# A change to a kernel

A Trainium2 kernel in Tile for eight cores. Each change is traced through the code before it is run; then its result is given, and at the end why.

## The inputs

From the reference program:

~~~python
D_MODEL = 1024
BATCH = 1
SEQ = 256
DEPTH = 2
GRID_W = 64
CTX_LEN = 256
RMS_EPS = 1e-6
N_MOD = 9
D_FF = 2816
POOL_WINDOWS = (2, 4, 8, 16)
POOL_GROUPS = len(POOL_WINDOWS)
POOL_DIM = D_MODEL // 2
POOL_GROUP_DIM = POOL_DIM // POOL_GROUPS
MLA_HEADS = D_MODEL // 128
QK_NOPE_DIM = 64
QK_ROPE_DIM = 32
QK_HEAD_DIM = QK_NOPE_DIM + QK_ROPE_DIM
V_HEAD_DIM = 64
Q_LORA_RANK = 768
KV_LORA_RANK = 256
ROPE_AXIS_DIM = QK_ROPE_DIM // 2
ROPE_THETA = 10000.0
ATTN_SCALE = 1.0 / math.sqrt(QK_HEAD_DIM)
QBLOCK = 128
AB_IN_DIM = POOL_DIM + Q_LORA_RANK + KV_LORA_RANK + QK_ROPE_DIM
AB_OUT_DIM = POOL_DIM + MLA_HEADS * V_HEAD_DIM
CONV_DIM = D_MODEL
CONV_WIDTH = 3
N_EVEN = (DEPTH + 1) // 2
N_ODD = DEPTH // 2
kernel_name = 'hybrid_pool_mla_shortconv_dit_block'
_drawn_inputs = setup_float32
def setup_float32(seed: int = 0) -> dict:
    key = jax.random.key(0)
    ks = jax.random.split(key, 24)
    def nrm(k, shape, scale):
        return jax.random.normal(k, shape, jnp.float32) * scale
    D, F = D_MODEL, D_FF
    return {
        'x': nrm(ks[0], (BATCH, SEQ, D), 1.0),
        'c': nrm(ks[1], (BATCH, D), 1.0),
        'ctx': nrm(ks[2], (BATCH, CTX_LEN, D), 1.0),
        'c_ctx': nrm(ks[3], (D,), 1.0),
        'norm_g': 1.0 + nrm(ks[4], (DEPTH, 3, D), 0.02),
        'w_mod': nrm(ks[5], (DEPTH, D, N_MOD * D), 0.5 * D ** -0.5),
        'b_mod': nrm(ks[6], (DEPTH, N_MOD * D), 0.02),
        'ffn_w_gate': nrm(ks[7], (DEPTH, 2, D, F), D ** -0.5),
        'ffn_w_up': nrm(ks[8], (DEPTH, 2, D, F), D ** -0.5),
        'ffn_w_down': nrm(ks[9], (DEPTH, 2, F, D), F ** -0.5),
        'ab_w_in': nrm(ks[10], (N_EVEN, D, AB_IN_DIM), D ** -0.5),
        'pool_w': nrm(ks[11], (N_EVEN, POOL_GROUPS, POOL_GROUP_DIM, POOL_GROUP_DIM), POOL_GROUP_DIM ** -0.5),
        'pool_scale': 1.0 + nrm(ks[12], (N_EVEN, POOL_DIM), 0.1),
        'q_norm_g': 1.0 + nrm(ks[13], (N_EVEN, Q_LORA_RANK), 0.02),
        'w_uq': nrm(ks[14], (N_EVEN, Q_LORA_RANK, MLA_HEADS * QK_HEAD_DIM), Q_LORA_RANK ** -0.5),
        'kv_norm_g': 1.0 + nrm(ks[15], (N_EVEN, KV_LORA_RANK), 0.02),
        'w_ukv': nrm(ks[16], (N_EVEN, KV_LORA_RANK, MLA_HEADS * (QK_NOPE_DIM + V_HEAD_DIM)), KV_LORA_RANK ** -0.5),
        'ab_w_out': nrm(ks[17], (N_EVEN, AB_OUT_DIM, D), AB_OUT_DIM ** -0.5),
        'conv_w_in': nrm(ks[18], (N_ODD, D, 3 * CONV_DIM), D ** -0.5),
        'conv_w': nrm(ks[19], (N_ODD, CONV_WIDTH, CONV_DIM), CONV_WIDTH ** -0.5),
        'conv_w_out': nrm(ks[20], (N_ODD, CONV_DIM, D), CONV_DIM ** -0.5),
        'final_norm_g': 1.0 + nrm(ks[21], (D,), 0.02),
    }
def setup_float32(seed=0):
    import zlib
    import numpy as np
    out = dict(_drawn_inputs(seed))
    spreads = {}
    factors = {'ctx': 4.654,
     'norm_g': 3.898,
     'q_norm_g': 8.0,
     'w_uq': 2.669,
     'kv_norm_g': 8.0,
     'final_norm_g': 2.765}
    for name, (base, spread) in spreads.items():
        noise = np.random.default_rng([zlib.crc32(name.encode()), seed]).standard_normal(out[name].shape)
        drawn = base * np.exp(spread * noise) if base else spread * noise
        out[name] = __import__('jax').numpy.asarray(drawn.astype(out[name].dtype))
    for name, factor in factors.items():
        out[name] = (out[name] * factor).astype(out[name].dtype)
    return out
def setup_inputs():
    return {k: jnp.asarray(v).astype(jnp.bfloat16) for k, v in setup_float32(0).items()}
~~~

## The kernel

This version passes the check below. Parts that the changes do not touch are left out, as marked.

~~~python
import math
import numpy as np
import ml_dtypes
from concourse import mybir
import concourse.bass as bass
BF = mybir.dt.bfloat16
FH = mybir.dt.float16
F32 = mybir.dt.float32
I32 = mybir.dt.int32
AF = mybir.ActivationFunctionType
ALU = mybir.AluOpType
AX = mybir.AxisListType
GROUPS = [list(range(8))]
ALL = ("core_a", "core_b", "hbm")
EPS = 1e-6
SCALE = 1.0 / math.sqrt(96.0)
FB = 2
W1, W2, WM = 16, 8, 12
T = 16
def input_shard_spec():
    return {
        "x": (None, ALL, None),
# ... lines 23 to 36 left out
def _perm():
    return np.array([32 * R + 16 * h + t for h in range(2) for R in range(8) for t in range(T)])
def _rope():
    tok = np.arange(256)
    f = np.power(np.float32(10000.0), -np.arange(0, 16, 2, dtype=np.float32) / np.float32(16))
    ar = (tok // 64)[:, None].astype(np.float32) * f
    ac = (tok % 64)[:, None].astype(np.float32) * f
    cos = np.concatenate([np.cos(ar), np.cos(ar), np.cos(ac), np.cos(ac)], 1)
    sin = np.concatenate([np.sin(ar), np.sin(ar), np.sin(ac), np.sin(ac)], 1)
    return cos.astype(np.float32), sin.astype(np.float32)
# ... lines 47 to 59 left out
def kernel(tc, ins, outs):
    E = mybir.EngineType
    with tc.manual_schedule(engines={E.PE, E.DVE, E.Activation, E.Pool, E.SP}):
        _body(tc, ins, outs)
def _body(tc, ins, outs):
    nc = tc.nc
    out = outs[0]
    P = 128
# ... lines 68 to 71 left out
    two = np.tile(np.eye(32), (2, 2))
    sel_d = nc.inline_tensor(np.concatenate([np.tile(np.eye(T), (8, 1)), np.concatenate([two, 0 * two], 0)], 1).astype(bf), name="c_sel")
# ... lines 74 to 78 left out
    with tc.sbuf_pool(name="sb", bufs=1) as sb, tc.psum_pool(name="ps", bufs=1) as pp:
        V, A, TE, G = nc.vector, nc.scalar, nc.tensor, nc.gpsimd
        def tile(shape, dt, name):
            return sb.tile(list(shape), dt, name=name)
        def rot(shape, dt, name, bufs=2):
            return sb.tile(list(shape), dt, name=name, tag=name, bufs=bufs)
        def ptile(shape, dt, tag):
            return pp.tile(list(shape), dt, name="ps_" + tag, tag=tag, bufs=2 if tag in "gu" else 1)
        def after(dma, ins_):
            tc.add_manual_dep(dma.ins, ins_.ins.name, mybir.DependencyInfo(mybir.DependencyClass.Sync, mybir.DependencyReason.DATA), reason="pace")
        shared = []
        def rtile(shape, dt, name):
            t = tile(shape, dt, name)
            shared.append(t)
            return t
        NMOD = (32, 64, 24, 24, 24, 24)
        r_mod = [rtile([P, 8, n], F32, f"r_mod{i}") for i, n in enumerate(NMOD)]
        NU, NR = 14, 14
# ... lines 97 to 117 left out
        A.dma_start(out=cc2[:, 1:2], in_=ins["c_ctx"][:].rearrange("(p o) -> p o", o=1))
# ... lines 119 to 122 left out
        def load_mod(w, l, k, c0, c1, step=1024):
            for c in range(c0, c1, step):
                nc.sync.dma_start(out=w[:, c:c + step], in_=ins["w_mod"][l, :, k * 3072 + c:k * 3072 + c + step])
        ident = tile([P, P], BF, "ident")
        A.activation(out=junk[:, 1:2], in_=junk[:, 0:1], func=AF.Silu)
        A.dma_start(out=ident[:], in_=ident_d[:, :])
# ... lines 129 to 134 left out
        A.activation(out=scf[:], in_=cc2[:], func=AF.Silu)
# ... lines 136 to 197 left out
        with tc.collective(replica_groups=GROUPS, shared_outs=[t[:] for t in shared], sems=nsem) as cc:
            sems = iter(cc.sems)
            def gather(dst, src, pattern, **sizes):
                s = next(sems)
                inc = cc.remote_dma_broadcast_einops(dst, src, remote_sem=s, repeat=pattern, sizes=sizes)
                cc.wait_inc(s, inc, acquire=[dst])
            def scatter(dst, src, pattern, **sizes):
                s = next(sems)
                inc = cc.remote_dma_broadcast_einops(dst, src, remote_sem=s, rearrange=pattern, sizes=sizes)
                cc.wait_inc(s, inc, acquire=[dst])
            iu, ip = iter(r_u), iter(r_p)
            FC = ((0, 128), (1, 128), (2, 96))
            t3 = lambda ap: ap.rearrange("p (r t) -> p r t", t=T)
            def bc8(ap, n=T):
                return ap.unsqueeze(2).to_broadcast([P, 8, n])
# ... lines 213 to 217 left out
            def mod_mm(idx, w, at, cols, j0, j1, tag="u", defer=False):
                n = (j1 - j0) * cols
                pm = ptile([P, 2 * n], F32, tag)
                for j in range(j0, j1):
                    o = 2 * cols * (j - j0)
                    TE.matmul(pm[:, o:o + 2 * cols], w[:, j * P:(j + 1) * P], scv[:, 0:2 * cols], start=True, stop=True)
                f = lambda: V.tensor_reduce(out=msend[idx][:, at // 2:at // 2 + n], in_=pm[:].rearrange("p (n w) -> p n w", w=2), axis=AX.X, op=ALU.add)
                return f if defer else f()
            def mod_send(idx):
                gather(r_mod[idx][:], msend[idx][:], "R p f -> S p R f")
            def mod_sum(idx):
                md = tile([P, NMOD[idx]], F32, f"modsum{idx}")
                V.tensor_reduce(out=md[:], in_=r_mod[idx][:].rearrange("p r f -> p f r"), axis=AX.X, op=ALU.add)
                return md
            bT, last = {}, {}
            SH, GS, GT = {}, {}, {}
            def ss_coef(key, l, k, m):
                mb = tile([P, 16], F32, "mb" + "%d%d%s" % key)
                V.tensor_tensor(out=mb[:], in0=m, in1=bT[l][:, k * 24:k * 24 + 16], op=ALU.add)
                gs = tile([P, 8], F32, "gs" + "%d%d%s" % key)
                V.scalar_tensor_tensor(out=gs[:], in0=mb[:, 8:16], scalar=1.0, in1=ng(l, k), op0=ALU.add, op1=ALU.mult)
                GS[key], SH[key] = gs[:], mb[:, 0:8]
            def gate_coef(key, l, k, m, mul):
                g2 = tile([P, 8], F32, "gt" + "%d%d%s" % key)
                V.tensor_tensor(out=g2[:], in0=m, in1=bT[l][:, k * 24 + 16:k * 24 + 24], op=ALU.add)
                if mul != 1.0:
                    V.tensor_scalar(out=g2[:], in0=g2[:], scalar1=mul, scalar2=None, op0=ALU.mult)
                GT[key] = g2[:]
# ... lines 246 to 260 left out
            def square(h):
                sq = rot([P, 8, T], BF, "sq", 4)
                V.tensor_tensor(out=sq[:], in0=h[:], in1=h[:], op=ALU.mult)
                return sq
            def mean_sq(sq):
                pms = ptile([P, T], F32, "st")
                TE.matmul(pms[:], epsl[:, 0:P], epsl[:, P:P + T], start=True, stop=False)
                for c in range(8):
                    TE.matmul(pms[:], ones[:], sq[:, c, :], start=False, stop=(c == 7))
                return pms
            def mean_sq2(sq):
                pms = ptile([P, 2 * T], F32, "st")
                TE.matmul(pms[:], epsl[:, 0:P], epsl[:, P:P + 2 * T], start=True, stop=False)
                for c in range(8):
                    TE.matmul(pms[:], ones[:], sq[:, c, :, :].rearrange("p a t -> p (a t)"), start=False, stop=(c == 7))
                return pms[:, 0:T], pms[:, T:2 * T]
            def stats(h):
                return mean_sq(square(h))
            def rs_b(rs):
                return rs[:].unsqueeze(1).to_broadcast([P, 8, T])
            def scaled(h, key):
                hg = rot([P, 8, T], F32, "hn", 4)
                V.tensor_tensor(out=hg[:], in0=h[:], in1=bc8(GS[key]), op=ALU.mult)
                return hg
            def norm_tail(*jobs, mid=None):
                normed(*((hg[:], hg, pms) for hg, pms, key in jobs), mid=mid)
                us = rot([P, len(jobs), 8, T], FH, "us%d" % len(jobs), 4 if len(jobs) == 1 else 1)
                for i, (hg, pms, key) in enumerate(jobs):
                    V.tensor_tensor(out=us[:, i], in0=hg[:], in1=bc8(SH[key]), op=ALU.add)
                last["own"] = us
                out = [send_u(us[:, i]) for i in range(len(jobs))]
                return out if len(jobs) > 1 else out[0]
            def norm_own(hg, pms, key, out):
                normed((hg[:], hg, pms))
                V.tensor_tensor(out=out, in0=hg[:], in1=bc8(SH[key]), op=ALU.add)
# ... lines 296 to 310 left out
            def send_u(us):
                d = next(iu)
                gather(d[:].rearrange("p r c t -> p r (c t)"), us.rearrange("p c t -> p (c t)"), "R p f -> S p R f")
                return d
            def sum_up(d):
                y = ptile([P, 8, T], F32, "y")
                for c in range(8):
                    TE.matmul(y[:, c, :], d[c // 4][:, (c % 4) * P:(c % 4 + 1) * P], sel[:, 0:T], start=True, stop=True)
                return y
            def update(h, d, gkey, y=None):
                y = sum_up(d) if y is None else y
                tmp = rot([P, 8, T], F32, "tmp")
                i = V.tensor_tensor(out=tmp[:], in0=y[:], in1=bc8(GT[gkey]), op=ALU.mult)
                V.tensor_tensor(out=h[:], in0=h[:], in1=tmp[:], op=ALU.add)
                return i
            def down(pairs, n, tag="o"):
                po = ptile([P, 512], F32, "o%d" % n if tag == "o" else tag)
                for i, (a, b) in enumerate(pairs):
                    TE.matmul(po[:], a, b[:, n * 512:(n + 1) * 512], start=(i == 0), stop=(i == len(pairs) - 1))
                return po
            def push(po, n, d, eng):
                pt = rot([P, 512], FH, "part%d" % n)
                i = (A.copy if eng is A else V.tensor_copy)(out=pt[:], in_=po[:])
                scatter(d[n][:], pt[:], "R (S t) f -> S (R t) f", t=T)
                last["push"] = i
            class Half:
                def __init__(self, u, w, tag="y"):
                    self.tag = tag
                    self.u, (self.wg, self.wu, self.wd) = u, w
                    self.sg = rot([P, 3, P], F32, "sg")
                    self.hh = rot([P, 3, P], FH, "hh")
                def mm(self, ps, w, ch, m):
                    for k in range(8):
                        TE.matmul(t3(ps), w[:, k, ch * P:ch * P + m], self.u[:, :, k, :], start=(k == 0), stop=(k == 7))
                def g(self, a=0, b=3):
                    if a == 0:
                        self.pg = ptile([P, 3, P], F32, "g")
                    for ch, m in FC[a:b]:
                        self.mm(self.pg[0:m, ch, :], self.wg, ch, m)
                    if b == 3:
                        A.activation(out=self.sg[:, 0:2, :], in_=self.pg[:, 0:2, :], func=AF.Silu)
                        A.activation(out=self.sg[0:96, 2, :], in_=self.pg[0:96, 2, :], func=AF.Silu)
                def up(self):
                    self.up_mm(0)
                    self.up_mm(1)
                    self.up_hh()
                    self.up_mm(2)
                def up_mm(self, ch):
                    if ch == 0:
                        self.pu = ptile([P, 2, P], F32, "u")
                    if ch < 2:
                        self.mm(self.pu[:, ch, :], self.wu, ch, P)
                        return
                    pv = ptile([96, P], F32, self.tag)
                    self.mm(pv[:], self.wu, 2, 96)
                    V.scalar_tensor_tensor(out=self.hh[0:96, 2, :], in0=pv[:], scalar=1.0 / 16, in1=self.sg[0:96, 2, :],
                                           op0=ALU.mult, op1=ALU.mult)
                def up_hh(self):
                    V.scalar_tensor_tensor(out=self.hh[:, 0:2, :], in0=self.pu[:], scalar=1.0 / 16, in1=self.sg[:, 0:2, :],
                                           op0=ALU.mult, op1=ALU.mult)
                def down(self, d):
                    for n in range(2):
                        push(down([(self.hh[0:m, ch, :], self.wd[0:m, ch, :]) for ch, m in FC], n), n, d, A)
                def down_both(self, d):
                    po = [ptile([P, 512], F32, "o%d" % n) for n in range(2)]
                    for n, ch in ((0, 0), (0, 1), (1, 0), (0, 2), (1, 1), (1, 2)):
                        m = FC[ch][1]
                        TE.matmul(po[n][:], self.hh[0:m, ch, :], self.wd[0:m, ch, n * 512:(n + 1) * 512], start=(ch == 0), stop=(ch == 2))
                        if ch == 2:
                            push(po[n], n, d, A)
            def warm(n, tag="g", w=P):
                d = ptile([P, 512], F32, tag)
                for _ in range(n):
                    TE.matmul(d[:, 0:w], ones[:], warmer[:, 0:w], start=True, stop=True)
# ... lines 385 to 402 left out
            def mod0(j0, j1):
                for j in range(j0, j1):
                    TE.matmul(pm[:].rearrange("p a b c -> p (a b c)")[:, 4 * j:4 * j + 4], wm0[0][:, j * P:(j + 1) * P], scv[:, 0:4], start=True, stop=True)
# ... lines 406 to 427 left out
            def sum0(s, si):
                V.tensor_reduce(out=m0[s][:], in_=r_mod[0][:].rearrange("p r (f a) -> p a f r", a=2)[:, si], axis=AX.X, op=ALU.add)
# ... lines 430 to 447 left out
            H = {n: Half(u0[n], w_a0, "o1") for n, s in order}
# ... lines 449 to 470 left out
            def coefs1(s, si):
                gate_coef((0, 0, s), 0, 0, m1v[:, 0:8, si], 8.0)
                ss_coef((0, 1, s), 0, 1, m1v[:, 8:24, si])
# ... lines 474 to 516 left out
            class KV:
                def __init__(self, i):
                    self.i, self.n = i, 2 * T
                    self.pz = ptile([P, 4, 2 * T], F32, "g")
                def z(self, u):
                    a, b = ((0, 64), (32, 96))[self.i]
                    rows = (slice(0, 64), slice(64, 128))[self.i]
                    for c in range(2):
                        for k in range(8):
                            TE.matmul(t3(self.pz[:, c, :]), w_kv[:, k, c * P:(c + 1) * P], u[:, :, k, :], start=(k == 0), stop=(k == 7))
                    for k in range(8):
                        TE.matmul(t3(self.pz[rows, 2, :]), wkr[:, k, a:b], u[:, :, k, :], start=(k == 0), stop=(k == 7))
                def zev(self):
                    n = self.n
                    self.sq = tile([P, 2, n], BF, f"kvsq{self.i}")
                    A.activation(out=self.sq[:], in_=self.pz[:, 0:2, :], func=AF.Square)
                    self.hz = tile([P, 2, n], F32, f"kvhz{self.i}")
                    self.last = A.copy(out=self.hz[:], in_=self.pz[:, 0:2, :])
                    if self.i == 0:
                        self.kt = tile([64, n], FH, "kvkt")
                        V.tensor_tensor(out=self.kt[:], in0=self.pz[0:64, 2, :], in1=ktab[:], op=ALU.mult)
                    else:
                        A.copy(out=snd[self.i][64:128, 2, :], in_=self.pz[64:128, 2, :])
                def ss(self, tag):
                    n = self.n
                    self.ps = ptile([P, n], F32, tag)
                    TE.matmul(self.ps[:], epsl[:, 0:P], epsl[:, P:P + n], start=True, stop=False)
                    for c in range(2):
                        TE.matmul(self.ps[:], ones4[:], self.sq[:, c, :], start=False, stop=(c == 1))
                    if self.i == 0:
                        TE.matmul(self.pz[64:128, 3, :], sel[0:64, 16:80], self.kt[:], start=True, stop=True)
                        A.copy(out=snd[0][64:128, 2, :], in_=self.pz[64:128, 3, :])
                def norm(self, fill=()):
                    n = self.n
# ... lines 551 to 564 left out
                def keys(self, tag):
                    r, n, o = r_kv[self.i], self.n, 256 * self.i
                    pk = ptile([P, 8, n], F32, tag)
                    for c in range(3):
                        TE.matmul(pk[:], wk3[:, c, :], r[:, :, c, :], start=(c == 0), stop=(c == 2))
                    A.copy(out=kx[:, o:o + 8 * n], in_=pk[:].rearrange("p r t -> p (r t)"))
                def gap(self):
                    n = self.n
                    self.zv = tile([P, 2, 8, n], FH, f"kvzv{self.i}")
                    G.tensor_copy(out=self.zv[:], in_=r_kv[self.i][:, :, 0:2, :].rearrange("p r c t -> p c r t"))
                def vals(self, tag, copy):
                    n, o = self.n, 256 * self.i
                    nb, z = 8 * n // P, self.zv[:].rearrange("p c r t -> p c (r t)")
                    pv = ptile([P, nb, 64], F32, tag)
                    for b in range(nb):
                        for c in range(2):
                            TE.matmul(pv[:, b, :], z[:, c, b * P:(b + 1) * P], wv[:, c, :], start=(c == 0), stop=(c == 1))
                    copy(out=vt[:, o // P:o // P + nb, :], in_=pv[:])
            zp = tile([P, 2, P], FH, "zp")
            zw = tile([P, 2, 64], FH, "zw")
            def zq(h):
                pz = ptile([96, P], F32, "o%d" % h)
                for k in range(8):
                    TE.matmul(t3(pz[:]), w_q[:, k, :], uh[h][:, :, k, :], start=(k == 0), stop=(k == 7))
                zs = rot([96, P], FH, "zqs")
                A.copy(out=zs[:], in_=pz[:])
                gather(r_zq[h][:], zs[:], "R p f -> S p R f")
                sq = rot([96, P], BF, "sqq")
                A.activation(out=sq[:], in_=pz[:], func=AF.Square)
                return sq
            sss = tile([P, 2], F32, "sss")
            def ssq(*sq):
                ps = ptile([P, 2], F32, "st")
                for h in range(2):
                    TE.matmul(ps[:, h:h + 1], sq[h][:], ones4[0:96, 0:1], start=True, stop=True)
                return ps
            def ssq_send(ps):
                i = V.tensor_copy(out=sss[:], in_=ps[:])
                gather(r_ss[:], sss[:], "R p f -> S p R f")
                return i
            def pool_z(h):
                pz = ptile([P, P], F32, "u")
                for k in range(8):
                    TE.matmul(t3(pz[:]), w_pl[:, k, :], uh[h][:, :, k, :], start=(k == 0), stop=(k == 7))
                A.copy(out=zp[:, h, :], in_=pz[:])
            def pool_w():
                pw = ptile([P, 2, 64], F32, "y")
                for h in range(2):
                    TE.matmul(pw[:, h, :], zp[:, h, :], wpool[:], start=True, stop=True)
                A.copy(out=zw[:], in_=pw[:])
            wm1 = [None] * 3
            wci = tile([P, 8, 3, P], BF, "wci")
            wco = tile([P, 1024], BF, "wco")
            def load_l1(k, n=384):
                wm1[k] = rot([P, 3072], BF, "wm", 3)
                for c in range(0, 3072, n):
                    yield nc.sync.dma_start(out=wm1[k][:, c:c + n], in_=ins["w_mod"][1, :, k * 3072 + c:k * 3072 + c + n])
            def load_more():
                for c in range(1152, 3072, 384):
                    yield nc.sync.dma_start(out=wm0[2][:, c:c + 384], in_=ins["w_mod"][0, :, 2 * 3072 + c:2 * 3072 + c + 384])
                yield nc.sync.dma_start(out=wpool[:], in_=ins["pool_w"][0, 0])
                yield nc.sync.dma_start(out=band[:], in_=band_d[bass.ds(pid, 1), :, :, :].rearrange("o p h f -> (o p) h f"))
                yield nc.sync.dma_start(out=wo[0:64, :], in_=ins["ab_w_out"][0, bass.ds(pid * 64 + 512, 64), :])
                yield nc.sync.dma_start(out=wo[64:128, :], in_=ins["ab_w_out"][0, bass.ds(pid * 64, 64), :])
            def load_conv():
                n = 2
                for j in (1, 2, 0):
                    for k in range(0, 8, n):
                        yield nc.sync.dma_start(out=wci[:, k:k + n, j, :], in_=ins["conv_w_in"][0, k * P:(k + n) * P, bass.ds(pid * 128 + j * 1024, 128)]
                                                .rearrange("(k p) f -> p k f", p=P))
            def load_wco():
                for c in (0, 512):
                    yield nc.sync.dma_start(out=wco[:, c:c + 512], in_=ins["conv_w_out"][0, :, c:c + 512])
            def run(gen, n=99, gate=None):
                for i in range(n):
                    dma = next(gen, None)
                    if dma is None:
                        return
                    if gate is not None and i == 0:
                        after(dma, gate)
            sqA = zq(0)
            sqB = zq(1)
# ... lines 647 to 655 left out
            update(hT["gB"], rp["gB"], (0, 0, "g"), yg)
            run(load_more(), gate=ssq_send(ps_ss))
            w_b0, g_b0 = load_ffn(0, 1, pairs="u")
            run(g_b0)
            run(load_l1(0))
            sq, hg = square(hT["gB"]), scaled(hT["gB"], (0, 1, "g"))
            ycat = tile([P, 256], FH, "ycat")
            qx = tile([P, 256], FH, "qx")
            def q_of(h):
                pq = ptile([P, P], F32, "u")
                for c in range(8):
                    TE.matmul(pq[:], wq[:, c, :], r_zq[h][:, c, :], start=(c == 0), stop=(c == 7))
                return lambda: V.tensor_tensor(out=qx[:, h * P:(h + 1) * P], in0=pq[:], in1=qtab[:, h * P:(h + 1) * P], op=ALU.mult)
            KH = KV(0)
            KH.z(uo)
            KH.zev()
            stB = mean_sq(sq)
            q0 = q_of(0)
            KH.ss("y")
            q1 = q_of(1)
            norm_own(hg, stB, (0, 1, "g"), ug[:, 1])
            warm(5, "o0")
            KG = KV(1)
            KG.z(ug)
            KG.zev()
            KH.norm()
            def rs_q():
                x, y, r, q, z = (tile([P, 2], F32, "rq_" + n) for n in "xyrqz")
                return [z[:, 0:1], z[:, 1:2]], (
                    lambda: V.tensor_reduce(out=x[:], in_=r_ss[:].rearrange("p r h -> p h r"), axis=AX.X, op=ALU.add),
                    lambda: V.tensor_scalar(out=x[:], in0=x[:], scalar1=1.0 / 3.0 / SCALE / SCALE, scalar2=EPS / SCALE / SCALE, op0=ALU.mult, op1=ALU.add),
                    lambda: V.tensor_scalar(out=y[:].bitcast(I32), in0=x[:].bitcast(I32), scalar1=-0.5, scalar2=1594953728.0, op0=ALU.mult, op1=ALU.add),
                    lambda: V.tensor_tensor(out=r[:], in0=x[:], in1=y[:], op=ALU.mult),
                    lambda: V.tensor_tensor(out=r[:], in0=r[:], in1=y[:], op=ALU.mult),
                    lambda: V.scalar_tensor_tensor(out=q[:], in0=r[:], scalar=-2.2533052, in1=r[:], op0=ALU.add, op1=ALU.mult),
                    lambda: V.scalar_tensor_tensor(out=z[:], in0=q[:], scalar=2.2825189, in1=y[:], op0=ALU.add, op1=ALU.mult))
            s_ps, pr, ri, prT, mx = {}, {}, {}, {}, {}
            def scores(h):
                s_ps[h] = ptile([P, 512], F32, "g")
                TE.matmul(s_ps[h][:], qx[:, h * P:(h + 1) * P], kx[:], start=True, stop=True)
            def smax(h):
                mx[h] = tile([P, 1], F32, f"mx{h}")
                V.reduce_max(out=mx[h][:], in_=s_ps[h][:], axis=AX.X)
            def soft(h):
                nmx = tile([P, 1], F32, f"nmx{h}")
                V.scalar_tensor_tensor(out=nmx[:], in0=mx[h][:], scalar=-1.0, in1=rsq[h], op0=ALU.mult, op1=ALU.mult)
                pr[h] = tile([P, 512], FH, f"pr{h}")
                sm = tile([P, 1], F32, f"sm{h}")
                A.activation(out=pr[h][:], in_=s_ps[h][:], func=AF.Exp, bias=nmx[:], scale=rsq[h], accum_out=sm[:])
                ri[h] = (sm, tile([P, 1], F32, f"ri{h}"))
            def prob(h):
                V.reciprocal(out=ri[h][1][:], in_=ri[h][0][:])
                V.tensor_scalar(out=pr[h][:], in0=pr[h][:], scalar1=ri[h][1][:], scalar2=None, op0=ALU.mult)
                pT = ptile([P, 4, P], FH, "u")
                for j in range(4):
                    TE.transpose(pT[:, j, :], pr[h][:, j * P:(j + 1) * P], identh[:])
                return pT
            def prob_ev(h, pT, copy):
                prT[h] = tile([P, 4, P], FH, f"prT{h}")
                copy(out=prT[h][:], in_=pT[:])
            def pv(h):
                o_ps = ptile([64, P], F32, ("y", "st")[h])
                for j in range(4):
                    TE.matmul(o_ps[:], vt[:, j, :], prT[h][:, j, :], start=(j == 0), stop=(j == 3))
                A.copy(out=ycat[0:64, h * P:(h + 1) * P], in_=o_ps[:])
            def proj(h, eng):
                for n in range(2):
                    push(down([(ycat[:, h * P:(h + 1) * P], wo[:])], n, "og"[h]), n, d[h], eng[n])
            warm(3, "o0")
            KG.ss("st")
            pool_z(1)
            rsq, steps = rs_q()
            q0()
            KG.norm(steps)
            steps[-1]()
            q1()
            KH.keys("o1")
            warm(8, "o0")
            pool_w()
            mod_mm(2, wm0[2], 0, 1, 0, 24, "st")
            mod_send(2)
            KH.gap()
            py = ptile([64, 256], F32, "o0")
            for h in range(2):
                TE.matmul(py[:], zw[:, h, :], band[:, h, :], start=(h == 0), stop=(h == 1))
            V.tensor_scalar(out=ycat[64:128, :], in0=py[:], scalar1=tabB[0:64, 85:86], scalar2=None, op0=ALU.mult)
            KG.keys("y")
            scores(0)
            KG.gap()
            smax(0)
            scores(1)
            KH.vals("o1", A.copy)
            soft(0)
            warm(20, "o0")
            smax(1)
            soft(1)
            KG.vals("y", V.tensor_copy)
            warm(8, "o0")
            pT0 = prob(0)
            pT1 = prob(1)
            prob_ev(0, pT0, V.tensor_copy)
            pv(0)
            prob_ev(1, pT1, V.tensor_copy)
            pv(1)
            d = [next(ip), next(ip)]
            md2 = mod_sum(2)
            ss_coef((0, 2, "h"), 0, 2, md2[:, 0:16])
            gate_coef((0, 2, "h"), 0, 2, md2[:, 16:24], 8.0)
            proj(0, (A, V))
            proj(1, (A, V))
            warm(14, "o0")
            A.activation(out=junk[:, 1:2], in_=junk[:, 0:1], func=AF.Silu)
            HN = ("hA", "hB")
            class Late:
                def __init__(self, d, gkey, key, n="hB"):
                    self.d, self.gkey, self.key, self.n = d, gkey, key, n
                def a(self):
                    update(hT[self.n], self.d, self.gkey)
                    self.sq, self.hg = square(hT[self.n]), scaled(hT[self.n], self.key)
                def b(self):
                    self.st = mean_sq(self.sq)
                def c(self, mid=None):
                    return norm_tail((self.hg, self.st, self.key), mid=mid)
            i = update(hT["hA"], d[0], (0, 1, "h"))
            w_a1, g_a1 = load_ffn(1, 0, dd=256)
            run(g_a1, 4, gate=i)
            run(load_l1(1))
            run(g_a1)
            w_b1, g_b1 = load_ffn(1, 1)
            red = [mod_mm(3, wm1[0], 0, 1, 0, 24, defer=True)]
            warm(6, "o0")
            sq, hg = square(hT["hA"]), scaled(hT["hA"], (0, 2, "h"))
            for f in red:
                f()
            stA = mean_sq(sq)
            us = [norm_tail((hg, stA, (0, 2, "h")))]
            late = Late(d[1], (0, 1, "h"), (0, 2, "h"))
            late.a()
            warm(24)
            mod_send(3)
            def late_mod(k):
                def f():
                    mod_mm(3 + k, wm1[k], 0, 1, 0, 24)
                    mod_send(3 + k)
                    warm(6)
                return f
            def late_coefs(k):
                def f():
                    md = mod_sum(3 + k)
                    ss_coef((1, k, "h"), 1, k, md[:, 0:16])
                    gate_coef((1, k, "h"), 1, k, md[:, 16:24], 64.0 if k == 1 else 8.0)
                return f
            def ffn_stage(us, w, gkey, key, late, mid=None, end=None, first=True, L=Late):
                X = Half(us[0], w)
                d = [next(ip), next(ip)]
                if hasattr(late, "sq"):
                    late.b()
                    us.append(late.c())
                    warm(8 if first else 5)
                    X.g()
                    X.up()
                else:
                    X.g(0, 2)
                    late.a()
                    X.g(2, 3)
                    X.up_mm(0)
                    late.b()
                    X.up_mm(1)
                    us.append(late.c(X.up_hh))
                    X.up_mm(2)
                X.down_both(d[0])
                if mid:
                    mid()
                Y = Half(us[1], w)
                Y.g()
                LA = L(d[0], gkey, key, "hA")
                if first:
                    LA.a()
                Y.up_mm(0)
                Y.up_mm(1)
                Y.up_hh()
                if first:
                    LA.b()
                    a = LA.c(lambda: Y.up_mm(2))
                else:
                    Y.up_mm(2)
                    LA.a()
                Y.down_both(d[1])
                if not first:
                    LA.b()
                    a = LA.c()
                if end:
                    end()
                else:
                    warm(W1)
                return [a], L(d[1], gkey, key)
            us, late = ffn_stage(us, w_b0, (0, 2, "h"), (1, 0, "h"), late, late_coefs(0), late_mod(1))
            g_conv = load_conv()
            run(g_conv, 9, gate=last["push"])
            def mid1():
                run(load_l1(2), gate=last["push"])
                run(g_conv)
                run(load_wco())
                late_coefs(1)()
            us, late = ffn_stage(us, w_a1, (1, 0, "h"), (1, 1, "h"), late, mid1, late_mod(2))
            zc = tile([P, 258], FH, "zc")
            V.memset(zc[:], 0.0)
            identf = tile([P, P], F32, "identf")
            V.tensor_copy(out=identf[:], in_=ident[:])
            selw = tile([P, 240], BF, "selw")
            V.memset(selw[:], 0.0)
            V.tensor_copy(out=selw[:, 112:128], in_=sel[:, 0:T])
            selm = tile([P, 8, T], F32, "selm")
            V.tensor_scalar(out=selm[:], in0=sel[:, 0:T].unsqueeze(1).to_broadcast([P, 8, T]), scalar1=1.0 / 1024.0, scalar2=None, op0=ALU.mult)
            nat = lambda ap, h: ap.rearrange("p (r h t) -> p h r t", h=2, t=T)[:, h]
            taps = tile([P, 3, P], FH, "taps")
            for w in range(3):
                G.tensor_scalar(out=taps[:, w, :], in0=identh[:], scalar1=tabB[:, 82 + w:83 + w], scalar2=None, op0=ALU.mult)
            bg = tile([P, 2, P], F32, "bg")
            for h in range(2):
                pc = [ptile([P, P], F32, t) for t in ("g", "u", "g")]
                for j in (1, 2, 0):
                    for k in range(8):
                        TE.matmul(t3(pc[j][:]), wci[:, k, j, :], us[h][:, :, k, :], start=(k == 0), stop=(k == 7))
                    if (h, j) == (0, 1):
                        late.a()
                    if (h, j) == (0, 2):
                        late.b()
                        us.append(late.c())
                        late_coefs(2)()
                cg = tile([P, P], F32, f"cg{h}")
                i = A.copy(out=cg[:], in_=pc[1][:])
                if h == 0:
                    run(g_b1, 6, gate=i)
                i = V.tensor_tensor(out=nat(zc[:, 1:257], h), in0=t3(pc[2][:]), in1=t3(cg[:]), op=ALU.mult)
                A.copy(out=bg[:, h, :], in_=pc[0][:])
                warm((16, 0)[h], "o0")
                if h == 0:
                    run(g_b1, 8, gate=i)
            yb = tile([P, 2, P], FH, "yb")
            d = [next(ip), next(ip)]
            yc = []
            for h in range(2):
                yc.append(ptile([P, P], F32, ("st", "y")[h]))
                for w in range(3):
                    TE.matmul(t3(yc[h][:]), taps[:, w, :], nat(zc[:, w:w + 256], h), start=(w == 0), stop=(w == 2))
                V.scalar_tensor_tensor(out=yb[:, h, :], in0=yc[h][:], scalar=1.0 / 64, in1=bg[:, h, :], op0=ALU.mult, op1=ALU.mult)
            for h in range(2):
                for n in range(2):
                    push(down([(yb[:, h, :], wco[:])], n, "og"[h]), n, d[h], (A, V)[n])
                if h == 0:
                    run(g_b1, gate=last["push"])
            warm(16, "o0")
            rT = tile([P, 4, P], F32, "rT")
            rh = {n: rT[:, i, :] for i, n in enumerate(("hB", "hA", "g", "f"))}
            wide = {}
            for n, ap in (("g", GT[(1, 2, "h")]), ("f", fg)):
                wide[n] = tile([P, 8, T], F32, "wide_" + n)
                G.tensor_copy(out=wide[n][:], in_=bc8(ap))
            def rows(tag, i, *aps):
                ps = ptile([P, len(aps), P], F32, tag)
                for j, ap in enumerate(aps):
                    TE.transpose(ps[:, j, :], ap.rearrange("p c t -> p (c t)"), identf[:])
                A.copy(out=rT[:, i:i + len(aps), :], in_=ps[:])
            update(hT["hA"], d[0], (1, 1, "h"))
            sq = square(hT["hA"])
            hg = scaled(hT["hA"], (1, 2, "h"))
            warm(11, "o0")
            st = mean_sq(sq)
            warm(4)
            us = [norm_tail((hg, st, (1, 2, "h")))]
            rows("u", 1, hT["hA"][:], wide["g"][:], wide["f"][:])
            late = Late(d[1], (1, 1, "h"), (1, 2, "h"))
            late.a()
            warm(10)
            rows("u", 0, hT["hB"][:])
            class Fin:
                def __init__(self, d, gkey, key, n="hB"):
                    self.d, self.n, self.h = d, n, HN.index(n)
                def a(self):
                    y = ptile([P, P], F32, "g")
                    for c in range(8):
                        TE.matmul(y[:], selw[:, 112 - T * c:240 - T * c], self.d[c // 4][:, (c % 4) * P:(c % 4 + 1) * P], start=(c == 0), stop=(c == 7))
                    t, self.hg = (tile([P, P], F32, f"{n}{self.h}") for n in ("ft", "fg"))
                    self.ss = tile([P, 1], F32, f"fss{self.h}")
                    V.tensor_tensor(out=t[:], in0=y[:], in1=rh["g"], op=ALU.mult)
                    V.tensor_tensor(out=t[:], in0=t[:], in1=rh[self.n], op=ALU.add)
                    V.scalar_tensor_tensor(out=self.hg[:], in0=t[:], scalar=1.0, in1=t[:], op0=ALU.mult, op1=ALU.mult, accum_out=self.ss[:])
                    V.tensor_tensor(out=self.hg[:], in0=t[:], in1=rh["f"], op=ALU.mult)
                def b(self):
                    self.st = ptile([P, 1], F32, "st")
                    TE.matmul(self.st[:], epsl[:, 0:P], epsl[:, P:P + 1], start=True, stop=False)
                    TE.matmul(self.st[:], selm[:].rearrange("p c t -> p (c t)"), self.ss[:], start=False, stop=True)
                def c(self, mid=None):
                    y, r, q = (tile([P, 1], F32, f"{n}{self.h}") for n in ("fy", "fr", "fq"))
                    V.tensor_scalar(out=y[:].bitcast(I32), in0=self.st[:].bitcast(I32), scalar1=-0.5, scalar2=1594953728.0, op0=ALU.mult, op1=ALU.add)
                    V.tensor_scalar(out=r[:], in0=self.st[:], scalar1=y[:], scalar2=y[:], op0=ALU.mult, op1=ALU.mult)
                    V.tensor_scalar(out=self.hg[:], in0=self.hg[:], scalar1=y[:], scalar2=None, op0=ALU.mult)
                    V.scalar_tensor_tensor(out=q[:], in0=r[:], scalar=-2.2533052, in1=r[:], op0=ALU.add, op1=ALU.mult)
                    fs = tile([P, P], BF, f"fs{self.h}")
                    V.scalar_tensor_tensor(out=fs[:], in0=q[:].to_broadcast([P, P]), scalar=2.2825189, in1=self.hg[:], op0=ALU.add, op1=ALU.mult)
                    gather(r_fin[self.h][:].rearrange("p (c f) -> p c f", c=8), fs[:], "R (c t) f -> S (R t) c f", c=8)
                    nc.sync.dma_start(out=out[0].rearrange("(r h t) d -> h r t d", h=2, t=T)[self.h], in_=r_fin[self.h][:])
            us, late = ffn_stage(us, w_b1, (1, 2, "h"), None, late, first=False, L=Fin)
            late.a()
            warm(12)
            late.b()
            warm(12)
            late.c()
~~~

## The check

Each version is built for the chip and then run in the instruction-level simulator with its race detector on. The run must end, and the outputs must be finite and agree with the reference within bounds. A version can fail by a data race, a semaphore race, a deadlock, NaN or inf, wrong values, a read of memory that it has not written, or a refusal by the build. The simulator fills memory that was never written with NaN and refuses most reads of bytes that still belong to an earlier tile. Tile gives a tile its slot at its first write; tiles of one tag take their slots in the order in which the code first writes them, while other ready work may be reordered; a deadlock over slots is found when the kernel is built.

## Change 1, to the kernel above

~~~diff
--- before.py
+++ after.py
@@ -854,8 +854,7 @@
             run(g_conv, 9, gate=last["push"])
             def mid1():
                 run(load_l1(2), gate=last["push"])
-                run(g_conv)
-                run(load_wco())
+                run(g_conv, 2)
                 late_coefs(1)()
             us, late = ffn_stage(us, w_a1, (1, 0, "h"), (1, 1, "h"), late, mid1, late_mod(2))
             zc = tile([P, 258], FH, "zc")
@@ -877,16 +876,19 @@
                 for j in (1, 2, 0):
                     for k in range(8):
                         TE.matmul(t3(pc[j][:]), wci[:, k, j, :], us[h][:, :, k, :], start=(k == 0), stop=(k == 7))
+                    if j == 1:
+                        cg = tile([P, P], F32, f"cg{h}")
+                        i = A.copy(out=cg[:], in_=pc[1][:])
                     if (h, j) == (0, 1):
+                        run(g_conv, gate=i)
                         late.a()
                     if (h, j) == (0, 2):
                         late.b()
                         us.append(late.c())
                         late_coefs(2)()
-                cg = tile([P, P], F32, f"cg{h}")
-                i = A.copy(out=cg[:], in_=pc[1][:])
                 if h == 0:
-                    run(g_b1, 6, gate=i)
+                    run(load_wco(), gate=i)
+                    run(g_b1, 4)
                 i = V.tensor_tensor(out=nat(zc[:, 1:257], h), in0=t3(pc[2][:]), in1=t3(cg[:]), op=ALU.mult)
                 A.copy(out=bg[:, h, :], in_=pc[0][:])
                 warm((16, 0)[h], "o0")
~~~

### Trace

1. Hunks in order.
 - `mid1`: `run(g_conv)` becomes `run(g_conv, 2)` and `run(load_wco())` goes. This touches `wci`, `wco` and the SP queue.
 - Conv loop: the `cg{h}` tile and its `A.copy` from `pc[1]` (tag "u") move to just after the j == 1 matmuls.
 - At (0, 1): `run(g_conv, gate=i)` is added before `late.a()`.
 - After the j loop for h == 0: `run(load_wco(), gate=i)`, then `run(g_b1, 4)` with no gate, in place of `run(g_b1, 6, gate=i)`.
 - No shape, tile size, collective or PSUM tag is altered.

2. Count of `load_conv`: j in (1, 2, 0), k in 0, 2, 4, 6, so 12 DMAs. `run(g_conv, 9, gate=last["push"])` issues j=1 (4), j=2 (4) and j=0 k=0. `run(g_conv, 2)` in `mid1` issues j=0 k=2 and k=4. `range(2)` calls `next` exactly twice, so nothing is drawn and lost. One remains: `wci[:, 6:8, 0, :]`.

3. Is that last piece written before its read? `run(g_conv, gate=i)` stands under `(h, j) == (0, 1)`, in the first trip. The trips for h=0 are j=1, then 2, then 0; the matmuls reading `wci[:, 6, 0, :]` and `wci[:, 7, 0, :]` belong to the third. The DMA is therefore earlier in program order, and the dependency tracker sees a write followed by a read. The j=1 and j=2 trips read only the pieces of the first nine DMAs. For h=1 the whole tile is present. No unwritten bytes are read.

4. Does the gate make a cycle? The last `wci` DMA waits on `A.copy(out=cg[:], in_=pc[1][:])`. That copy needs the eight j=1 matmuls, which need `wci[..., 1, :]` and `us[0]`. None needs the twelfth DMA. PE then does j=2 and the late work, and stops before j=0, k=6 until the DMA lands. The copy precedes any ACT work of `late.c()` in the queue, so ACT does not wait on PE work behind that stop. The chain copy → DMA → j=0 matmuls runs one way.

5. Could SP, being held at the gate, starve something that the copy needs? Earlier entries on SP are `load_l1(2)` and the two conv pieces, issued in `mid1`. `late_mod(2)` reads `wm1[2]` from those, before the conv. Loads behind the held one are `wco` and `g_b1`, first needed after the copy. Even if a `late.c()` gather were issued from SP, it would sit behind a DMA whose gate depends on `us[0]`, already sent in the preceding stage, and on the j=1 pieces of `wci`, issued before it.

6. `wco`: who writes it before its read? `load_wco` yields two DMAs, c = 0 and 512, covering 1024 columns. `run` drains both, the first gated on the same `i`, still the h=0 copy since `i` is rebound to the `V.tensor_tensor` only afterwards. The reader is `down([(yb[:, h, :], wco[:])], ...)`, after the whole conv loop. Both columns blocks are tracked writes ahead of it, and `wco` is a dedicated tile with no earlier reader.

7. `g_b1`: the draws become 4, 8 and the rest, instead of 6, 8 and the rest. `load_ffn` is left out, so its length and tags are not visible. The final `run(g_b1, gate=last["push"])` takes up to 99, and stands before `ffn_stage(us, w_b1, ...)`, so the two displaced loads still precede their readers. Order inside the generator is unchanged. The lost gate on its first DMA only paces; slot reuse and WAR waits come from tile tracking, not from `after`.

8. The moved copy: `cg` is named `cg0`, then `cg1`, one tile each as before. `pc[1]` is a "u" tile, fully written with `stop=(k == 7)` when copied; ACT may read PSUM and write fp32 SBUF. Within the trips "u" is first written at j=1, "g" at j=2 and again at j=0; with two slots per tag this order is untouched, and releasing "u" sooner cannot block. PE writes to other banks during j=2 ("g"), so the copy meets no PE write in its own bank.

9. `i` in the remaining lines: `i = V.tensor_tensor(... in0=t3(pc[2][:]), in1=t3(cg[:]))` reads `cg` after the copy under the same name, with one PSUM input. It then gates `run(g_b1, 8, gate=i)`, as before. For h=1 `cg` and `i` are rebound at j == 1, and no later h=1 gate uses `i`. The new name is always defined before use.

10. Weighing: the riskiest new access is the gated DMA into `wci[:, 6:8, 0, :]` after the conv has begun. It closes on the loop order `for j in (1, 2, 0)` with the issue at (0, 1), and on the gate's copy needing only j=1. The hidden body of `load_ffn` leaves a small residue. The forecast is a pass, with the loads merely paced later.

Verdict before the run: it passes the check (chance of passing: 93 in 100).

### Result

The version passed the check.

## Why change 1 passed

A near version read memory that it had not written, or went out of bounds:

~~~text
concourse.bass_interp.WorkerFailure: Worker process crashed during simulation: 1 (exit code 1), 2 (exit code 1), 3 (exit code 1), 4 (exit code 1), 5 (exit code 1), 6 (exit code 1), 7 (exit code 1), 8 (exit code 1)
Worker 1 raised RuntimeError: Attempt to read data for sbuf tensor wci_870 (id: 170) accessed memory that's uninitialized
(The other workers' errors are in this exception's `raised`, and on stderr.)
~~~

From that version to this one:

~~~diff
--- before.py
+++ after.py
@@ -877,5 +877,9 @@
                     for k in range(8):
                         TE.matmul(t3(pc[j][:]), wci[:, k, j, :], us[h][:, :, k, :], start=(k == 0), stop=(k == 7))
+                    if j == 1:
+                        cg = tile([P, P], F32, f"cg{h}")
+                        i = A.copy(out=cg[:], in_=pc[1][:])
                     if (h, j) == (0, 1):
+                        run(g_conv, gate=i)
                         late.a()
                     if (h, j) == (0, 2):
@@ -883,9 +887,6 @@
                         us.append(late.c())
                         late_coefs(2)()
-                cg = tile([P, P], F32, f"cg{h}")
-                i = A.copy(out=cg[:], in_=pc[1][:])
                 if h == 0:
-                    run(g_conv, gate=i)
-                    run(load_wco())
+                    run(load_wco(), gate=i)
                     run(g_b1, 4)
                 i = V.tensor_tensor(out=nat(zc[:, 1:257], h), in0=t3(pc[2][:]), in1=t3(cg[:]), op=ALU.mult)
~~~

The place most easily broken is the j=0 read of `wci`. `load_conv` yields 12 DMAs: 9 are drawn before the stage, 2 in `mid1`, leaving `wci[:, 6:8, 0, :]`. The h=0 matmuls of the third trip, j=0, read it at k=6 and 7. What keeps this right is `run(g_conv, gate=i)` under `if (h, j) == (0, 1)`: in program order the write precedes that read, so Tile makes the matmuls wait for the DMA. The gate needs `cg` copied at j=1, hence the moved `A.copy`; that copy depends only on j=1 matmuls, so no cycle forms.

The near version had `run(g_conv, gate=i)` after the j loop. There the h=0, j=0 matmuls were written before the DMA, so Tile could see only a write after a read, and the last piece was still unwritten. Its message names `wci_870` as uninitialized, which fits; the message does not name the reading instruction, but the conv matmuls are the only printed readers of `wci`, and of them only those of h=0, j=0 stood before the write of a piece that they read. `wco` may stay after the loop because its first reader is the `down` call after both trips.

On a chip. No chip run of this version is shown, and a pass in the simulator leaves that open.

The trace in hindsight. The forecast was right. Step 3 decided it, with the 9 + 2 + 1 = 12 count of step 2. Step 8 is right that the order of first writes of "g" and "u" is untouched; what moved is the copy of `pc[1]`, which now stands before the j=2 and j=0 matmuls and, for h=0, before `late.a()`. Step 7 rested on the left-out `load_ffn`, and step 5 left open which engine issues the gather of `late.c()`, which the printed code does not show. The pass settles both doubts for the simulator.

To carry over. When a generator of loads is split across a loop, count its yields and place each remaining load, in program order, before the trip that first reads its piece; check that its gate depends only on earlier trips.
